# A change to a kernel

A Trainium2 kernel in raw Bass. Each change is traced through the code before it is run; then its result is given, and at the end why.

## The inputs

From the reference program:

~~~python
D_MODEL = 1024
BATCH = 1
SEQ = 256
DEPTH = 2
EPS = 1e-6
GLA_HEADS = 4
GLA_DK = 128
GLA_DV = 256
GLA_GATE_RANK = 16
GLA_GATE_TAU = 16.0
GLA_CHUNK = 64
GLA_PROJ = GLA_HEADS * (2 * GLA_DK + 2 * GLA_DV) + GLA_GATE_RANK
SWA_HEADS = 16
SWA_KV_HEADS = 4
SWA_GROUP = SWA_HEADS // SWA_KV_HEADS
SWA_HEAD_DIM = 64
SWA_WINDOW = 128
SWA_BLOCK = 128
ROT_DIM = SWA_HEAD_DIM // 4
ROPE_THETA = 500000.0
PEER_HEADS = 8
PEER_N_KEYS = 128
PEER_EXPERTS = PEER_N_KEYS * PEER_N_KEYS
PEER_TOPK = 16
PEER_QDIM = 256
PEER_BLOCK = 128
DEPTH_2 = 1
RET_HEADS = 4
RET_DK = 256
RET_DV = 256
RET_CHUNK = 128
MLA_HEADS = 8
MLA_NOPE = 128
MLA_ROPE = 64
MLA_V = 128
MLA_Q_LORA = 384
MLA_KV_LORA = 256
ATTN_BLOCK = 128
ROPE_THETA_2 = 10000.0
N_GROUPS = 4
EXPERTS_PER_GROUP = 8
TOP_K = 2
D_EXPERT = 256
RET_QK_W = RET_HEADS * RET_DK
RET_V_W = RET_HEADS * RET_DV
MLA_V_W = MLA_HEADS * MLA_V
IN_W = sum(SPLITS)
_drawn_inputs = setup_inputs
def setup_inputs(seed=0):
    out = dict(first_inputs(seed))
    for name, value in second_inputs(seed + 1).items():
        if name != "x":
            out[name + "_2"] = value
    return out
def setup_inputs(seed=0):
    import zlib
    import numpy as np
    out = dict(_drawn_inputs(seed))
    spreads = {}
    factors = {'norm_g': 3.077,
     'gla_b_g2': 3.75,
     'gla_norm_g': 5.56,
     'kv_mod_b': 4.792,
     'kv_norm_g': 8.0,
     'swa_sinks': 6.986,
     'norm1_2': 7.397,
     'norm2_2': 4.484,
     'q_norm_2': 8.0,
     'kv_norm_2': 8.0,
     'b_grp_2': 8.0,
     'b_exp_2': 6.089,
     'final_norm_2': 2.844}
    for name, (base, spread) in spreads.items():
        noise = np.random.default_rng([zlib.crc32(name.encode()), seed]).standard_normal(out[name].shape)
        drawn = base * np.exp(spread * noise) if base else spread * noise
        out[name] = __import__('jax').numpy.asarray(drawn.astype(out[name].dtype))
    for name, factor in factors.items():
        out[name] = (out[name] * factor).astype(out[name].dtype)
    return out
~~~

## The kernel

This version passes the check below. Parts that the changes do not touch are left out, as marked.

~~~python
from contextlib import ExitStack
import numpy as np
import concourse.bass as bass
from concourse import mybir
F32 = mybir.dt.float32
F32R = mybir.dt.float32r
I32 = mybir.dt.int32
U32 = mybir.dt.uint32
ALU = mybir.AluOpType
ACT = mybir.ActivationFunctionType
AX = mybir.AxisListType
P = 128
D = 1024
T = 256
DC = D // P
TT = T // P
EPS = 1e-6
GH, GDV, GC = 4, 256, 64
# ... lines 19 to 28 left out
LOW = -3.0e38
# ... lines 30 to 40 left out
STREAM = [
    ("mod", 40),
    ("gla_gl", 1), ("gla_q", 4), ("gla_k", 4), ("gla_v", 8), ("gla_og", 8), ("gla_out", 8),
# ... lines 44 to 52 left out
VECS = [("mod_b", 160), ("ng0a", 8), ("ng0b", 8), ("ng1a", 8), ("ng1b", 8), ("kvg", 8), ("fing", 8), ("n1", 8),
        ("n2", 8), ("fin2", 8), ("gla_b", 4), ("gla_ng", 2), ("qn", 3), ("kvn", 2), ("c", 8), ("c2", 8),
# ... lines 55 to 133 left out
def block_program(nc, stream, vecs, xin, pos, wg2, subk, consts, consts_g, consts_s, consts2, out):
    ctx = ExitStack()
    with ctx:
        def sb(name, shape, dt=F32):
            return ctx.enter_context(nc.sbuf_tensor(name, shape, dt))
# ... lines 139 to 163 left out
        bank = [ctx.enter_context(nc.psum_tensor(f"bank{i}", [P, 512], F32)) for i in range(8)]
        def V(name):
            return vec[:, VO[name][0]:VO[name][1]]
# ... lines 167 to 182 left out
        def sem(name):
            if name not in sems:
                sems[name] = ctx.enter_context(nc.semaphore(name))
            return sems[name]
        counts = {}
        def signal(name):
            counts[name] = counts.get(name, 0) + 1
            return sem(name)
        def signalled(name):
            return counts[name]
# ... lines 193 to 208 left out
        def open_tile(name):
            n = tile_no[name] = len(tile_no)
            return bank[n % 4]
        def tile_of(name):
            return bank[tile_no[name] % 4]
        def full_sem(name):
            return full[tile_no[name] % 4]
        def filled(name):
            return tile_no[name] // 4 + 1
        def free_sem(name):
            return free[tile_no[name] % 4]
        def freed(name):
            return tile_no[name] // 4 + 2
# ... lines 222 to 294 left out
            return landed[(MO[name][0] + k) % RING]
        def landed_at(name, k):
            return 16 * ((MO[name][0] + k) // RING + 1)
        def square_sum_pe(pe, u, c):
            pe.wait_ge(sem("norm_squares"), squared(u, c))
            last = c == DC - 1
            mm = pe.matmul(bank[7][:, 0:T], ones, hT[:, c, :], start=(c == 0), stop=last)
            if u == "mid":
                pe.wait_ge(sem("mid_squares"), c + 1)
# ... lines 304 to 312 stand in the diff
                square_sum_pe(pe, u, c)
        def norm_pe(pe, u, src, n):
            pe.wait_ge(sem(f"{u}_squares"), 1)
            t = open_tile(f"n{u}_ss")
            pe.wait_ge(free_sem(f"n{u}_ss"), freed(f"n{u}_ss") - 1)
# ... lines 318 to 324 stand in the diff
            pe.wait_ge(free_sem(tile), freed(tile) - 1)
# ... lines 326 to 331 stand in the diff
            mm.then_inc(full_sem(tile), 1)
        def project_tokens(pe, name, src, tile, halves):
            for nh in range(halves):
                t = []
                for a in range(TT):
                    b = open_tile(f"{tile}{nh}{a}")
                    pe.wait_ge(free_sem(f"{tile}{nh}{a}"), freed(f"{tile}{nh}{a}") - 1)
                    t.append(b)
                for kp in range(4):
                    w = slot(name, nh * 4 + kp)
                    pe.wait_ge(landed_sem(name, nh * 4 + kp), landed_at(name, nh * 4 + kp))
                    for q in range(2):
                        for a in range(TT):
                            k = 2 * kp + q
                            mm = pe.matmul(t[a][:, :], src[:, k, a * P:(a + 1) * P], w[:, q * 512:(q + 1) * 512],
# ... lines 347 to 349 left out
                            if k == DC - 1:
                                mm.then_inc(full_sem(f"{tile}{nh}{a}"), 1)
# ... lines 352 to 369 left out
        def gla_pe(pe):
            project(pe, "gla_gl", 0, hT, "g_gl", fresh="0a")
            for h in range(GH):
                project(pe, "gla_q", h, hT, f"g_q{h}")
            pe.wait_ge(free_sem("g_gl"), freed("g_gl"))
            for h in range(GH):
# ... lines 376 to 378 left out
            for h in range(GH):
                project(pe, "gla_k", h, hT, f"g_k{h}")
            project_tokens(pe, "gla_v", hT, "g_v", 2)
            for c in range(8):
                project(pe, "gla_og", c, hT, f"g_og{c}")
            pe.wait_ge(sem("g_kd"), 1)
            for h in range(GH):
# ... lines 386 to 391 left out
            for h in range(GH):
# ... lines 393 to 398 left out
            for n in range(NCH):
                b, cs = n // 2, slice(n * GC, (n + 1) * GC)
                for h in range(GH):
                    if n == 0:
                        pe.wait_ge(free_sem(f"g_s{h}"), freed(f"g_s{h}"))
                    else:
                        pe.wait_ge(sem("g_state"), GH * (n - 1) + h + 1)
                    for e in range(2):
                        vs = slice(h * GDV + e * P, h * GDV + (e + 1) * P)
                        o = bank[4 + h][:, e * T + n * GC:e * T + (n + 1) * GC]
# ... lines 409 to 414 left out
                for h in range(GH if n < NCH - 1 else 0):
                    if n == 0:
                        pe.wait_ge(free_sem(f"g_kt{h}"), freed(f"g_kt{h}"))
                    ps = slice((n % 2) * GC, (n % 2 + 1) * GC)
                    t = open_tile(f"g_u{n}{h}")
                    pe.wait_ge(free_sem(f"g_u{n}{h}"), freed(f"g_u{n}{h}") - 1)
                    pe.matmul(t[:, 0:GDV], G.kt[ps, h, b, :], G.v[ps, b, h * GDV:(h + 1) * GDV],
                                         start=True, stop=True).then_inc(full_sem(f"g_u{n}{h}"), 1)
            for h in range(GH):
                pe.wait_ge(sem("g_sq"), h + 1)
                t = open_tile(f"g_ss{h}")
                pe.wait_ge(free_sem(f"g_ss{h}"), freed(f"g_ss{h}") - 1)
# ... lines 427 to 434 stand in the diff
                project(pe, f"peer{l}_q", j, hT, f"{n}_q{j}", fresh=f"{l}b" if j == 0 else None)
            pe.wait_ge(sem(f"{n}_subk"), 16)
            for a in range(TT):
                for h in range(PH):
                    pe.wait_ge(free_sem(f"{n}_q{2 * h + 1}"), freed(f"{n}_q{2 * h + 1}"))
                    if h == 0:
                        pe.wait_ge(free_sem(f"{n}_q15"), freed(f"{n}_q15"))
                    t = open_tile(f"{n}_s{a}{h}")
                    pe.wait_ge(free_sem(f"{n}_s{a}{h}"), freed(f"{n}_s{a}{h}") - 1)
# ... lines 444 to 464 left out
            with pe.Fori(0, T // TURN) as it:
                for k in range(GROUPS):
# ... lines 467 to 472 left out
                    for s in range(4 * k, 4 * k + 4):
                        mm = pe.matmul(bank[4 + k][:, (s % 4) * P:(s % 4 + 1) * P], hot2[:, s, :].bitcast(F32),
# ... lines 475 to 484 left out
        def up_pe(pe, l, first, last):
            n = f"p{l}"
            with pe.Fori(first // 4, last // 4) as it:
                for k in range(4):
                    for j in range(2):
# ... lines 490 to 492 left out
                        for q in range(4):
                            ws = slice(q * P, (q + 1) * P)
                            for i, (wp, hp) in enumerate(((0, 0), (0, 1), (1, 0))):
                                mm = pe.matmul(bank[k][:, 0:T], w[:, wp, ws], h_parts[:, hp, 4 * j + q, :],
# ... lines 497 to 501 left out
        def down_pe(pe, l):
            n = f"p{l}"
            for b in range(4, 8):
                pe.matmul(bank[b][:, 0:384], C("cols")[0:1, 5:6].broadcast_to([1, P]), cst[0:1, 0:384],
                          start=True, stop=False, skip_group_check=True)
                pe.matmul(bank[b][:, 384:512], C("cols")[0:1, 5:6].broadcast_to([1, P]), cst[0:1, 0:P],
                          start=False, stop=False, skip_group_check=True)
            with pe.Fori(0, NK // 8) as it:
                for k in range(8):
                    for e in range(2):
# ... lines 512 to 516 left out
                        for a in range(TT):
                            for ap, wp in ((0, 0), (0, 1), (1, 0)):
                                mm = pe.matmul(bank[4 + 2 * a + e][:, :], a_parts[:, k % 2, ap, a * P:(a + 1) * P],
                                               w[:, wp, :], start=False, stop=False, skip_group_check=True)
                        mm.then_inc(sem(f"{n}_parts_free"), 1)
                    if k % 2:
                        m = k // 2
                        pe.wait_ge(sem(f"{n}_part"), it * 4 + (m + 2))
                        column(pe, bank[0][:, bass.ds(it * 4 + m, 1)], hT[:, 4 + (m + 3) % 4, 0:P]).then_inc(sem(f"{n}_summed"), 1)
            pe.wait_ge(sem(f"{n}_part"), 2 + NK // 2)
            column(pe, bank[0][:, NK // 2:NK // 2 + 1], hT[:, 7, 0:P]).then_inc(sem(f"{n}_sum"), 1)
# ... lines 528 to 560 left out
        def swa_pe(pe):
            for k in range(4):
                project(pe, "kv_k", k, hT, f"kv_k{k}", fresh="kv" if k == 0 else None)
# ... lines 564 to 570 left out
            for c in range(DC):
                project(pe, "swa_q", c, S.h, f"w_q{c}", fresh="1a" if c == 0 else None)
# ... lines 573 to 589 left out
            project_norm(pe, "swa_out", A.o, "w_out", "1b")
        def mix_pe(pe):
            for name in ("q", "k"):
                for c in range(8):
                    project(pe, f"ret_{name}", c, hT, f"r_{name}{c}", fresh="2a" if name == "q" and c == 0 else None)
            project_tokens(pe, "ret_v", hT, "r_v", 2)
            for c in range(8):
                project(pe, "ret_g", c, hT, f"r_g{c}")
            for c in range(3):
                project(pe, "mla_cq", c, hT, f"m_cq{c}")
            for c in range(2):
                project(pe, "mla_ckv", c, hT, f"m_ckv{c}")
            project(pe, "mla_kpe", 0, hT, "m_kpe")
            for c in range(8):
                project(pe, "gate_r", c, hT, f"r_gate{c}")
            for c in range(8):
                project(pe, "gate_m", c, hT, f"m_gate{c}")
# ... lines 607 to 643 left out
            for c in range(DC):
                project(pe, "ret_o", c, M.y, f"r_o{c}")
# ... lines 646 to 672 left out
            for nh in range(2):
                w = slot("mla_uv", nh)
                pe.wait_ge(landed_sem("mla_uv", nh), landed_at("mla_uv", nh))
                for a in range(TT):
                    t = open_tile(f"m_v{nh}{a}")
                    pe.wait_ge(free_sem(f"m_v{nh}{a}"), freed(f"m_v{nh}{a}") - 1)
# ... lines 679 to 683 left out
                    mm.then_inc(full_sem(f"m_v{nh}{a}"), 1)
# ... lines 685 to 700 left out
            for c in range(DC):
                project(pe, "mla_o", c, A.o, f"m_out{c}")
            pe.wait_ge(sem("merged"), 1)
            project_norm(pe, "mix_out", M.mg, "mix", "2b")
        def moe_pe(pe):
# ... lines 706 to 727 left out
            for e in range(NE // 2):
                t = open_tile(f"e_b{e}")
                pe.wait_ge(free_sem(f"e_b{e}"), freed(f"e_b{e}") - 1)
                for k in range(2):
                    mm = pe.matmul(t[:, k * T:(k + 1) * T], cst[0:NE, 2 * e + k:2 * e + k + 1].broadcast_to([NE, P]),
# ... lines 733 to 738 left out
            def up(e_par, k, step):
                for m in range(2):
                    for f in range(2):
                        for j in range(2):
# ... lines 743 to 745 left out
                            for q in range(4):
                                for i, (wp, hp) in enumerate(((0, 0), (0, 1), (1, 0))):
                                    mm = pe.matmul(bank[2 * e_par + m][:, f * T:(f + 1) * T],
# ... lines 749 to 754 left out
            def down(k, step, hidden, start=False, stop=False):
                pe.wait_ge(sem("e_hlow"), hidden)
                for f in range(2):
                    for e in range(2):
# ... lines 759 to 761 left out
                        for a in range(TT):
                            for i, (ap, wp) in enumerate(((0, 0), (0, 1), (1, 0))):
                                mm = pe.matmul(bank[4 + 2 * a + e][:, :], a_parts[:, ap, f, a * P:(a + 1) * P],
# ... lines 765 to 786 left out
        G, R, A, S, M, E, B, G2 = (Bag() for _ in range(8))
        G2.r2 = None
        ph = Place()
        G.gl = ph(T)
        G.wg2 = ph(4 * P)
        G.cst = ph(NCG)
        G.q = ph(GH * T).rearrange("p (h t) -> p h t", h=GH)
        G.k = ph(GH * T).rearrange("p (h t) -> p h t", h=GH)
        G.kd = ph(GH * T).rearrange("p (h t) -> p h t", h=GH)
        G.z = ph(GH * T).rearrange("p (h t) -> p h t", h=GH)
        G.b = ph(GH * T).rearrange("p (h t) -> p h t", h=GH)
        G.e = ph(GH * T).rearrange("p (h t) -> p h t", h=GH)
        G.e2 = ph(GH * T).rearrange("p (h t) -> p h t", h=GH)
        G.dec = ph(GH * NCH).rearrange("p (h n) -> p h n", h=GH)
        G.v = ph(2 * D).rearrange("p (a n) -> p a n", a=2)
        G.kt = ph(GH * T).rearrange("p (h b k) -> p h b k", h=GH, b=2)
        G.sm = ph(GH * T).rearrange("p (h t) -> p h t", h=GH)
        G.st = ph(GH * 2 * GDV).rearrange("p (h s e) -> p h s e", h=GH, s=2)
        G.sq = ph(4 * T).rearrange("p (h e t) -> p h e t", h=2, e=2)
        G.r = ph(GH * T).rearrange("p (h t) -> p h t", h=GH)
        G.og = ph(8 * T).rearrange("p (c t) -> p c t", c=8)
        G.o = ph(8 * T).rearrange("p (c t) -> p c t", c=8)
# ... lines 809 to 896 left out
        def squares_act(act, u, tile=None):
            for c in range(DC):
                if tile is not None:
                    act.wait_ge(free_sem(f"{tile}{c}"), freed(f"{tile}{c}"))
                act.activation(hT[:, c, :], xT[:, c, :], ACT.Square).then_inc(sem("norm_squares"), 1)
                if u == "mid":
                    act.activation(M.sq2[:, c, :], xT[:, c, :], ACT.Square, scale=V("fing")[:, c:c + 1])\
                       .then_inc(sem("mid_squares"), 1)
        def root_act(act, u, r):
# ... lines 906 to 909 left out
            else:
                act.wait_ge(sem("square_sum"), NORMS.index(u) + 1)
                act.activation(r, bank[7][:, 0:T], ACT.Ln, scale=1.0 / D, bias=eps_col).then_inc(signal("norm_ln"), 1)
            act.wait_ge(sem("norm_ln"), signalled("norm_ln"))
            act.activation(r, r, ACT.Exp, scale=-0.5).then_inc(sem("norm_root"), 1)
        def shift_act(act, u, shifts, dst=None):
            dst = hT if dst is None else dst
# ... lines 917 to 919 left out
        def copy_act(act, dst, name, src=None, func=ACT.Copy):
            act.wait_ge(full_sem(name), filled(name))
            t = tile_of(name)
            act.activation(dst, t[:, 0:T] if src is None else src(t), func).then_inc(free_sem(name), 1)
            act.wait_ge(free_sem(name), freed(name))
        def mod_act(act):
            act.activation(cact[:, 0:8], V("c"), ACT.Sigmoid).then_inc(signal("csig"), 1)
            act.wait_ge(sem("csig"), signalled("csig"))
            act.activation(cact[:, 8:16], V("c2"), ACT.Sigmoid).then_inc(signal("csig"), 1)
            act.wait_ge(sem("csig"), signalled("csig"))
        def rope_act(act):
            act.wait_ge(sem("rope_args"), 1)
            act.activation(rope_c[:, :], rope_c[:, :], ACT.Sin).then_inc(signal("rope_sin"), 1)
            act.wait_ge(sem("rope_sin"), signalled("rope_sin"))
            act.activation(rope_s[:, :], rope_s[:, :], ACT.Sin).then_inc(signal("rope_sin"), 1)
            act.wait_ge(sem("rope_sin"), signalled("rope_sin"))
        def gla_act(act):
            copy_act(act, G.gl, "g_gl")
            for h in range(GH):
# ... lines 939 to 956 stand in the diff
                act.wait_ge(sem("g_o"), h + 1)
                if h >= 2:
                    act.wait_ge(free_sem(f"g_ss{h - 2}"), freed(f"g_ss{h - 2}"))
                act.activation(G.sq[:, h % 2, :, :], bank[4 + h][:, :].rearrange("p (e t) -> p e t", e=2),
                                         ACT.Square).then_inc(signal("g_sq"), 1)
                act.wait_ge(sem("g_sq"), signalled("g_sq"))
            root_act(act, "g", G.r)
        def peer_act(act, l):
            n = f"p{l}"
            for j in range(16):
                copy_act(act, R.q[:, j, :], f"{n}_q{j}")
            for a in range(TT):
                for h in range(PH):
                    copy_act(act, R.s[:, a, 2 * h:2 * h + 2, :], f"{n}_s{a}{h}",
# ... lines 971 to 980 left out
            def gelu(i, k, count):
                act.wait_ge(sem(f"{n}_half_free"), HALVES + count)
                act.activation(W[:, i, :], bank[k][:, 0:T], ACT.Gelu).then_inc(sem(f"{n}_gelu"), 1)
# ... lines 984 to 1003 left out
            with act.Fori(0, T // TURN) as it:
                for i, k in enumerate(SCALED_G):
# ... lines 1006 to 1009 left out
                    for s in range(4 * k, 4 * k + 4):
                        tok = bass.ds(it * TURN + s, 1)
                        ins = act.activation(hot1[:, s, :], hot1[:, s, :], ACT.Relu, scale=mean[:, 3, tok],
                                             bias=route[:, 2, tok])
                    ins.then_inc(sem(f"{n}_scaled_hot"), 1)
# ... lines 1015 to 1034 left out
        def back_act(act, n):
            act.wait_ge(sem(f"{n}_sum"), 1)
            for a in range(4):
                act.activation(B.y[:, a, :], bank[4 + a][:, :], ACT.Copy).then_inc(signal(f"{n}_ysb"), 1)
                act.wait_ge(sem(f"{n}_ysb"), signalled(f"{n}_ysb"))
        def attention_act(act, n, heads):
            for h in range(heads):
                for b, cols in ((0, slice(0, P)), (1, slice(P, 3 * P))):
                    if h == 0 and b == 0:
                        act.wait_ge(sem(f"{n}_max"), 1)
                    ins = act.activation(A.p[:, h, cols], A.p[:, h, cols], ACT.Exp, bias=A.x[:, b, h:h + 1],
                                         accum_out=A.l[:, b, h:h + 1])
                ins.then_inc(signal(f"{n}_exp"), 1)
                act.wait_ge(sem(f"{n}_exp"), signalled(f"{n}_exp"))
        def attention_copies_act(act, n, heads):
            for h in range(heads):
                copy_act(act, A.pt[:, h % 2, :], f"{n}_pt{h}", lambda t: t[:, 0:384])
        def swa_act(act):
            for k in range(4):
                copy_act(act, S.k[:, k, :], f"kv_k{k}")
            for a in range(TT):
                copy_act(act, S.v[:, a, :], f"kv_v0{a}", lambda t: t[:, :])
            for c in range(DC):
                copy_act(act, S.q[:, c, :], f"w_q{c}")
# ... lines 1059 to 1063 left out
        def mix_act(act):
            for c in range(8):
                copy_act(act, M.q[:, c, :], f"r_q{c}")
            for c in range(8):
                copy_act(act, M.k[:, c, :], f"r_k{c}")
            for nh in range(2):
                for a in range(TT):
                    copy_act(act, M.v[:, a, nh * 512:(nh + 1) * 512], f"r_v{nh}{a}", lambda t: t[:, :])
            for c in range(8):
                copy_act(act, M.g[:, c, :], f"r_g{c}", func=ACT.Silu)
            for c in range(3):
                copy_act(act, M.cq[:, c, :], f"m_cq{c}")
            for c in range(2):
                copy_act(act, M.ckv[:, c, :], f"m_ckv{c}")
            copy_act(act, M.kp[:, 0, :], "m_kpe")
            act.activation(M.sqc, M.cq, ACT.Square).then_inc(sem("cq_squares"), 1)
            act.activation(M.sqk, M.ckv, ACT.Square).then_inc(sem("ckv_squares"), 1)
            for c in range(8):
                copy_act(act, M.gr[:, c, :], f"r_gate{c}", func=ACT.Sigmoid)
            for c in range(8):
                copy_act(act, M.gm[:, c, :], f"m_gate{c}", func=ACT.Sigmoid)
            for h in range(RH):
                copy_act(act, M.y[:, 2 * h:2 * h + 2, :], f"r_y{h}", lambda t: t[:, :].rearrange("p (e t) -> p e t", e=2))
# ... lines 1087 to 1093 left out
            for i in range(12):
                copy_act(act, M.qn[:, i, :] if i < 8 else M.qp[:, i - 8, :], f"m_q{i}")
            for i in range(8):
                copy_act(act, M.kn[:, i, :], f"m_k{i}")
            for nh in range(2):
                for a in range(TT):
                    copy_act(act, M.vm[:, a, nh * 512:(nh + 1) * 512], f"m_v{nh}{a}", lambda t: t[:, :])
# ... lines 1101 to 1105 left out
        def moe_act(act):
# ... lines 1107 to 1112 left out
            copy_act(act, E.gt[0:NE, :], "e_gt", lambda t: t[0:NE, 0:T])
            for e in range(NE // 2):
                copy_act(act, E.gb[:, 2 * e:2 * e + 2, :], f"e_b{e}", lambda t: t[:, :].rearrange("p (e t) -> p e t", e=2))
# ... lines 1116 to 1124 left out
            def silu(par, up_halves):
                act.wait_ge(sem("e_half_free"), up_halves)
                act.activation(E.sa[:, par, :], bank[2 * par][:, :], ACT.Silu).then_inc(sem("e_silu"), 1)
# ... lines 1128 to 1151 left out
        def _(act):
            for dst, src in ((vec[:, :], vecs), (cst[:, :], consts), (xT[:, :, :], xin.rearrange("c p t -> p c t")),
                             (G.z.rearrange("p h t -> p (h t)")[:, 0:T].bitcast(I32), pos), (G.wg2[0:RANK, :], wg2),
                             (G.cst, consts_g)):
                act.dma_start(dst, src).then_inc(sem("loaded"), 16)
# ... lines 1157 to 1163 left out
            squares_act(act, "0b", "g_out")
# ... lines 1165 to 1197 left out
            dve.tensor_tensor(t, r, r, ALU.mult).then_inc(signal("dve_step"), 1)
            dve.wait_ge(sem("dve_step"), signalled("dve_step"))
            dve.scalar_tensor_tensor(t, t, -0.5, m, ALU.mult, ALU.mult).then_inc(signal("dve_step"), 1)
            dve.wait_ge(sem("dve_step"), signalled("dve_step"))
            dve.scalar_tensor_tensor(r, t, 1.5, r, ALU.add, ALU.mult).then_inc(signal("dve_step"), 1)
            dve.wait_ge(sem("dve_step"), signalled("dve_step"))
        def inv_root_dve(dve, u, r, t, tiles, width):
            for i, tile in enumerate(tiles):
                dve.wait_ge(full_sem(tile), filled(tile))
# ... lines 1207 to 1209 left out
        def norm_root_dve(dve, u):
            dve.wait_ge(sem("norm_ln"), ROOTS.index(u) + 1)
            mean_dve(dve, 0, bank[7][:, 0:T], D, signal("dve_step"), signalled("dve_step"))
            root_dve(dve, u, rs[:, :], hT[:, DC - 1, :])
        def scale_dve(dve, gains, name, dst=None, r=None):
            dst, r = hT if dst is None else dst, rs[:, :] if r is None else r
# ... lines 1216 to 1218 left out
        def norm_mid_dve(dve):
            norm_root_dve(dve, "mid")
            r1, r2 = rs[:, :], M.r[:, 0, :]
            dve.tensor_tensor(M.r[:, 1, :], r1, r1, ALU.mult).then_inc(signal("dve_step"), 1)
            dve.wait_ge(sem("dve_step"), signalled("dve_step"))
            dve.tensor_tensor(M.r[:, 1, :], bank[6][:, 0:T], M.r[:, 1, :], ALU.mult).then_inc(signal("dve_step"), 1)
            dve.wait_ge(sem("dve_step"), signalled("dve_step"))
# ... lines 1226 to 1228 left out
            for c in range(DC):
                dve.scalar_tensor_tensor(xT[:, c, :], xT[:, c, :], V("fing")[:, c:c + 1], r1, ALU.mult, ALU.mult)\
                   .then_inc(signal("dve_step"), 1)
                dve.wait_ge(sem("dve_step"), signalled("dve_step"))
# ... lines 1233 to 1236 left out
            dve.tensor_copy(h_parts[:, 0, :, :], hT[:, :, :]).then_inc(signal("dve_step"), 1)
            dve.wait_ge(sem("dve_step"), signalled("dve_step"))
            dve.tensor_tensor(h_parts[:, 1, :, :], hT[:, :, :], h_parts[:, 0, :, :].bitcast(F32), ALU.subtract).then_inc(sem(f"{n}_hparts"), 1)
        def update_dve(dve, tile, gate):
            for c in range(DC):
                dve.wait_ge(full_sem(f"{tile}{c}"), filled(f"{tile}{c}"))
# ... lines 1243 to 1248 left out
                dve.tensor_scalar(tmp, r, lim, step, op, ALU.mult).then_inc(signal("dve_step"), 1)
                dve.wait_ge(sem("dve_step"), signalled("dve_step"))
                dve.tensor_tensor(r, r, tmp, ALU.add).then_inc(signal("dve_step"), 1)
                dve.wait_ge(sem("dve_step"), signalled("dve_step"))
            dve.tensor_scalar(r, r, PI_IN, -PI_IN, ALU.min, ALU.max).then_inc(signal("dve_step"), 1)
            dve.wait_ge(sem("dve_step"), signalled("dve_step"))
        def mod_dve(dve):
# ... lines 1256 to 1259 left out
            dve.wait_ge(full_sem("mod"), filled("mod"))
            t = tile_of("mod")
            dve.tensor_tensor(modv[:, 0:40], t[:, 0:40], V("mod_b")[:, 0:40], ALU.add).then_inc(free_sem("mod"), 1)
# ... lines 1263 to 1268 left out
            dve.tensor_copy(ang, posi).then_inc(signal("dve_step"), 1)
            dve.wait_ge(sem("dve_step"), signalled("dve_step"))
            dve.tensor_scalar(ang, ang, inv, None, ALU.mult).then_inc(signal("dve_step"), 1)
            dve.wait_ge(sem("dve_step"), signalled("dve_step"))
            dve.tensor_scalar(k.bitcast(I32), ang, 1.0 / TWO_PI, None, ALU.mult).then_inc(signal("dve_step"), 1)
            dve.wait_ge(sem("dve_step"), signalled("dve_step"))
            dve.tensor_copy(kf, k.bitcast(I32)).then_inc(signal("dve_step"), 1)
            dve.wait_ge(sem("dve_step"), signalled("dve_step"))
            for c in (C1, C2, C3):
                dve.scalar_tensor_tensor(ang, kf, -c, ang, ALU.mult, ALU.add).then_inc(signal("dve_step"), 1)
                dve.wait_ge(sem("dve_step"), signalled("dve_step"))
            wrap(dve, ang, kf)
            dve.tensor_scalar(rope_s[:, :], ang, 1.0, None, ALU.mult).then_inc(signal("dve_step"), 1)
            dve.wait_ge(sem("dve_step"), signalled("dve_step"))
            dve.tensor_scalar(rope_c[:, :], ang, TWO_PI / 4, None, ALU.add).then_inc(signal("dve_step"), 1)
            dve.wait_ge(sem("dve_step"), signalled("dve_step"))
# ... lines 1285 to 1287 left out
            dve.tensor_scalar(rope_s[:, :], rope_s[:, :], sign, None, ALU.mult).then_inc(signal("dve_step"), 1)
            dve.wait_ge(sem("dve_step"), signalled("dve_step"))
        def gains_dve(dve, which):
            for i, g, at in which:
                dve.scalar_tensor_tensor(gain[:, i, :], modv[:, at:at + 8], 1.0, V(g), ALU.add, ALU.mult).then_inc(signal("dve_step"), 1)
            dve.wait_ge(sem("dve_step"), signalled("dve_step"))
        def products_dve(dve):
            c_b = cact[:, 0:8].unsqueeze(2).broadcast_to([P, DC, P])
# ... lines 1296 to 1304 left out
            dve.tensor_scalar(k, x, 1.0 / LN2, None, ALU.mult).then_inc(signal("dve_step"), 1)
            dve.wait_ge(sem("dve_step"), signalled("dve_step"))
            dve.tensor_copy(tmp2, k).then_inc(signal("dve_step"), 1)
            dve.wait_ge(sem("dve_step"), signalled("dve_step"))
            dve.scalar_tensor_tensor(x, tmp2, -LN2_HI, x, ALU.mult, ALU.add).then_inc(signal("dve_step"), 1)
            dve.wait_ge(sem("dve_step"), signalled("dve_step"))
            dve.scalar_tensor_tensor(x, tmp2, -LN2_LO, x, ALU.mult, ALU.add).then_inc(signal("dve_step"), 1)
            dve.wait_ge(sem("dve_step"), signalled("dve_step"))
            dve.tensor_scalar(k, tmp2, 127.0, None, ALU.add).then_inc(signal("dve_step"), 1)
            dve.wait_ge(sem("dve_step"), signalled("dve_step"))
            dve.tensor_scalar(k, k, 23, None, ALU.logical_shift_left).then_inc(signal("dve_step"), 1)
            dve.wait_ge(sem("dve_step"), signalled("dve_step"))
# ... lines 1317 to 1319 left out
            dve.tensor_scalar(dst, x, c[8], None, ALU.mult).then_inc(signal("dve_step"), 1)
            dve.wait_ge(sem("dve_step"), signalled("dve_step"))
            for i in range(7, 0, -1):
                dve.scalar_tensor_tensor(dst, dst, c[i], x, ALU.add, ALU.mult).then_inc(signal("dve_step"), 1)
                dve.wait_ge(sem("dve_step"), signalled("dve_step"))
            dve.scalar_tensor_tensor(dst, dst, 1.0, tmp, ALU.add, ALU.mult).then_inc(signal("dve_step"), 1)
            dve.wait_ge(sem("dve_step"), signalled("dve_step"))
        def gla_dve(dve):
            for h in range(GH):
                dve.wait_ge(full_sem(f"g_z{h}"), filled(f"g_z{h}"))
                t = tile_of(f"g_z{h}")
                dve.tensor_scalar(G.z[:, h, :], t[:, 0:T], V("gla_b")[:, h:h + 1], None, ALU.add).then_inc(free_sem(f"g_z{h}"), 1)
# ... lines 1332 to 1335 left out
            dve.scalar_tensor_tensor(G.z, G.z, 0.0, G.e, ALU.min, ALU.add).then_inc(signal("dve_step"), 1)
            dve.wait_ge(sem("dve_step"), signalled("dve_step"))
            for h in range(GH):
                dve.tensor_tensor_scan(G.b[:, h, :], G.cst[:, P:P + T], G.z[:, h, :], 0.0, ALU.mult, ALU.add).then_inc(signal("dve_step"), 1)
                dve.wait_ge(sem("dve_step"), signalled("dve_step"))
            dve.tensor_scalar(G.b, G.b, 1.0 / TAU, -87.0, ALU.mult, ALU.max).then_inc(signal("dve_step"), 1)
            dve.wait_ge(sem("dve_step"), signalled("dve_step"))
            exp_dve(dve, G.z, G.b, G.e, G.e2)
            dve.reciprocal(G.e, G.z).then_inc(signal("dve_step"), 1)
            dve.wait_ge(sem("dve_step"), signalled("dve_step"))
            dve.wait_ge(free_sem("g_k3"), freed("g_k3"))
            dve.tensor_tensor(G.k, G.k, G.e, ALU.mult).then_inc(signal("g_kq"), 1)
            dve.wait_ge(sem("g_kq"), signalled("g_kq"))
            k4 = G.k.rearrange("p h (n c) -> p (h n) c", c=GC)
            kd4 = G.kd.rearrange("p h (n c) -> p (h n) c", c=GC)
            z4 = G.z.rearrange("p h (n c) -> p (h n) c", c=GC)
            dve.tensor_copy(G.dec.rearrange("p h n -> p (h n)"), z4[:, :, GC - 1]).then_inc(signal("dve_step"), 1)
            dve.wait_ge(sem("dve_step"), signalled("dve_step"))
            dve.tensor_tensor(kd4, k4, z4[:, :, GC - 1:GC].broadcast_to([P, GH * NCH, GC]), ALU.mult).then_inc(signal("g_kd"), 1)
# ... lines 1355 to 1363 stand in the diff
                dve.tensor_tensor(G.sm[:, h, :].rearrange("p (b t) -> p b t", b=2),
# ... lines 1365 to 1370 stand in the diff
                    t = tile_of(f"g_u{n}{h}")
                    new = G.st[:, h, (n + 1) % 2, :]
                    if n == 0:
                        ins = dve.tensor_copy(new, t[:, 0:GDV])
                    else:
                        ins = dve.scalar_tensor_tensor(new, G.st[:, h, n % 2, :], G.dec[:, h, n:n + 1], t[:, 0:GDV],
                                                       ALU.mult, ALU.add)
# ... lines 1378 to 1391 stand in the diff
            iota16 = iota[:, 0:TOPK]
            parts_dve(dve, n, f"{l}b")
            for a in range(TT):
                v, ix, ixf = R.v[:, a], R.ix[:, a].bitcast(U32), R.ixf[:, a]
                for g in range(16):
                    if g % 2 == 0:
                        dve.wait_ge(free_sem(f"{n}_s{a}{g // 2}"), freed(f"{n}_s{a}{g // 2}"))
                    ins = dve.max(v[:, g, 0:8], R.s[:, a, g, :])
                ins.then_inc(signal("dve_step"), 1)
                dve.wait_ge(sem("dve_step"), signalled("dve_step"))
                for g in range(16):
                    dve.max_index(ix[:, g, 0:8], v[:, g, 0:8], R.s[:, a, g, :])
                    ins = dve.match_replace(R.s2[:, g, :], v[:, g, 0:8], R.s[:, a, g, :], LOW)
                ins.then_inc(signal("dve_step"), 1)
                dve.wait_ge(sem("dve_step"), signalled("dve_step"))
                for g in range(16):
                    ins = dve.max(v[:, g, 8:16], R.s2[:, g, :])
                ins.then_inc(signal("dve_step"), 1)
                dve.wait_ge(sem("dve_step"), signalled("dve_step"))
                for g in range(16):
                    ins = dve.max_index(ix[:, g, 8:16], v[:, g, 8:16], R.s2[:, g, :])
                ins.then_inc(signal("dve_step"), 1)
                dve.wait_ge(sem("dve_step"), signalled("dve_step"))
# ... lines 1415 to 1421 left out
                dve.tensor_tensor(c4, v4[:, :, 0, :].unsqueeze(3).broadcast_to([P, PH, TOPK, TOPK]),
                                             v4[:, :, 1, :].unsqueeze(2).broadcast_to([P, PH, TOPK, TOPK]), ALU.add).then_inc(signal("dve_step"), 1)
# ... lines 1424 to 1427 left out
                for h in range(PH):
                    ins = dve.max(R.cs[:, h, 0:8], R.cand[:, h, :])
                ins.then_inc(signal("dve_step"), 1)
                dve.wait_ge(sem("dve_step"), signalled("dve_step"))
                for h in range(PH):
                    dve.max_index(ci[:, h, 0:8], R.cs[:, h, 0:8], R.cand[:, h, :])
                    ins = dve.match_replace(R.cand2[:, h, :], R.cs[:, h, 0:8], R.cand[:, h, :], LOW)
                ins.then_inc(signal("dve_step"), 1)
                dve.wait_ge(sem("dve_step"), signalled("dve_step"))
                for h in range(PH):
                    ins = dve.max(R.cs[:, h, 8:16], R.cand2[:, h, :])
                ins.then_inc(signal("dve_step"), 1)
                dve.wait_ge(sem("dve_step"), signalled("dve_step"))
                for h in range(PH):
                    ins = dve.max_index(ci[:, h, 8:16], R.cs[:, h, 8:16], R.cand2[:, h, :])
                ins.then_inc(signal("dve_step"), 1)
# ... lines 1444 to 1446 left out
                dve.tensor_tensor(R.cs, R.cs, R.sum[:, 0:8].unsqueeze(2).broadcast_to([P, PH, TOPK]),
# ... lines 1448 to 1458 left out
                for f, (rank, wide) in enumerate(((R.caf, R.cand), (R.cbf, R.cand2))):
                    w3 = wide.rearrange("p h (k x) -> p (h k) x", x=TOPK)
                    w4 = wide.rearrange("p h (k x) -> p h k x", x=TOPK)
                    dve.tensor_tensor(w3, rank.unsqueeze(2).broadcast_to([P, P, TOPK]),
                                                 iota16.unsqueeze(1).broadcast_to([P, P, TOPK]), ALU.is_equal).then_inc(signal("dve_step"), 1)
                    dve.wait_ge(sem("dve_step"), signalled("dve_step"))
                    dve.tensor_tensor(w4, w4, i4[:, :, f, :].unsqueeze(2).broadcast_to(
# ... lines 1466 to 1474 left out
                dve.tensor_tensor(R.pick[:, a, 2, :].rearrange("p (h k) -> p h k", h=PH), R.cs,
                                            R.sum[:, 8:16].unsqueeze(2).broadcast_to([P, PH, TOPK]), ALU.mult).then_inc(signal(f"{n}_picked"), 1)
                dve.wait_ge(sem(f"{n}_picked"), signalled(f"{n}_picked"))
            for a in range(TT):
                dve.wait_ge(full_sem(f"{n}_rt{a}"), filled(f"{n}_rt{a}"))
# ... lines 1480 to 1485 left out
            def apply_tables(it, k):
                dve.wait_ge(sem(f"{n}_hot_free"), it * GROUPS + (GROUPS + k + 1))
                part = W[:, :, bass.ds(it * TURN + 4 * k, 4)]
                dve.tensor_tensor(part, part, bank[4 + k][:, :].rearrange("p (t i) -> p i t", t=4),
                                  ALU.mult).then_inc(sem(f"{n}_table_free"), 1)
            def ones2(it, k):
                dve.wait_ge(sem(f"{n}_hot_free"), it * GROUPS + (k + 1))
                dve.tensor_tensor(hot2[:, 4 * k:4 * k + 4, :], iota.unsqueeze(1).broadcast_to([P, 4, P]),
                                  route[:, 1, bass.ds(it * TURN + 4 * k, 4)].unsqueeze(2).broadcast_to([P, 4, P]),
                                  ALU.is_equal).then_inc(sem(f"{n}_hot2"), 1)
            def picked(it):
# ... lines 1497 to 1499 left out
                dve.scalar_tensor_tensor(part, part, 0.0, route[:, 2, bass.ds(it * TURN + 4 * k, 4)].unsqueeze(2)
                                         .broadcast_to([P, 4, P]), ALU.is_equal, ALU.mult).then_inc(sem(f"{n}_picked_hot"), 1)
# ... lines 1502 to 1532 left out
            first_b = cact[:, 0:8].unsqueeze(2).broadcast_to([P, DC, P])
            rest_b = cact[:, 8 * l:8 * l + 8].unsqueeze(2).broadcast_to([P, DC, P])
# ... lines 1535 to 1541 left out
            dve.tensor_tensor(modv[:, lo:hi], bank[0][:, 1:1 + hi - lo], V("mod_b")[:, lo:hi], ALU.add).then_inc(sem(f"{n}_mods"), 1)
# ... lines 1543 to 1546 left out
        def attention_dve(dve, n, heads, scale, mask, sinks, outp):
            for h in range(heads):
                dve.wait_ge(full_sem(f"{n}_s{h}"), filled(f"{n}_s{h}"))
# ... lines 1550 to 1556 left out
            if sinks is not None:
                sk = sinks.unsqueeze(1).broadcast_to([P, 2, heads])
# ... lines 1559 to 1569 left out
            if sinks is not None:
# ... lines 1571 to 1575 left out
            for h in range(heads):
                for b, cols in ((0, slice(0, P)), (1, slice(P, 3 * P))):
                    ins = dve.tensor_scalar(A.p[:, h, cols], A.p[:, h, cols], A.l[:, b, h:h + 1], None, ALU.mult)
                ins.then_inc(signal(f"{n}_p"), 1)
                dve.wait_ge(sem(f"{n}_p"), signalled(f"{n}_p"))
            for h in range(heads):
                dve.wait_ge(full_sem(f"{n}_o{h}"), filled(f"{n}_o{h}"))
# ... lines 1583 to 1585 left out
        def rotate_dve(dve, x, tile, cos, sin, tmp, name):
            dve.wait_ge(full_sem(tile), filled(tile))
# ... lines 1588 to 1594 left out
        def swa_dve(dve):
# ... lines 1596 to 1603 left out
            attention_dve(dve, "w", SH, SHD ** -0.5, S.mask, V("sinks"), outp)
            update_dve(dve, "w_out", mod(64 + 16))
        def mix_dve(dve):
            dve.wait_ge(sem("loaded2"), 16)
            c2 = lambda name: M.cst[:, C2O[name][0]:C2O[name][1]]
            cosb = c2("rcos").unsqueeze(1).broadcast_to([P, RH, T])
            sinb = c2("rsin").unsqueeze(1).broadcast_to([P, RH, T])
# ... lines 1611 to 1629 left out
            for h in range(RH):
                dve.wait_ge(full_sem(f"r_s{h}"), filled(f"r_s{h}"))
# ... lines 1632 to 1635 left out
            for h in range(RH):
                dve.wait_ge(full_sem(f"r_mean{h}"), filled(f"r_mean{h}"))
                t = tile_of(f"r_mean{h}")
                y = M.y[:, 2 * h:2 * h + 2, :]
                dve.scalar_tensor_tensor(y, t[:, 0:T].unsqueeze(1).broadcast_to([P, 2, T]), -1.0 / 256, y,
# ... lines 1641 to 1652 left out
            for c in range(3):
                dve.scalar_tensor_tensor(M.cq[:, c, :], M.cq[:, c, :], V("qn")[:, c:c + 1], rs[:, :],
# ... lines 1655 to 1657 left out
            for c in range(2):
                dve.scalar_tensor_tensor(M.ckv[:, c, :], M.ckv[:, c, :], V("kvn")[:, c:c + 1], G2.r2,
                                                   ALU.mult, ALU.mult).then_inc(signal("m_ckvn"), 1)
                dve.wait_ge(sem("m_ckvn"), signalled("m_ckvn"))
            for c in range(DC):
                dve.wait_ge(full_sem(f"r_o{c}"), filled(f"r_o{c}"))
# ... lines 1664 to 1676 left out
            for c in range(DC):
                dve.wait_ge(full_sem(f"m_out{c}"), filled(f"m_out{c}"))
# ... lines 1679 to 1684 left out
        def moe_dve(dve):
# ... lines 1686 to 1688 left out
            for a in range(TT):
                dve.wait_ge(full_sem(f"e_l{a}"), filled(f"e_l{a}"))
                t = tile_of(f"e_l{a}")
                dve.tensor_tensor(E.l[:, a, :], t[:, 0:NG + NE], V("rb"), ALU.add).then_inc(free_sem(f"e_l{a}"), 1)
# ... lines 1693 to 1696 left out
            def top(src):
                for a in range(TT):
                    ins = dve.max(E.m8[:, a, :], src[:, a, :])
                ins.then_inc(signal("dve_step"), 1)
                dve.wait_ge(sem("dve_step"), signalled("dve_step"))
                for a in range(TT):
                    ins = dve.max_index(i8[:, a, :], E.m8[:, a, :], src[:, a, :])
                ins.then_inc(signal("dve_step"), 1)
# ... lines 1705 to 1707 left out
            def iota_b(k):
                return iota[:, 0:k].unsqueeze(1).broadcast_to([P, TT, k])
            def bc(ap, k):
                return ap.broadcast_to([P, TT, k])
# ... lines 1712 to 1718 left out
            dve.tensor_tensor(t4, l4, E.oh.unsqueeze(3).broadcast_to([P, TT, NG, EG]), ALU.mult).then_inc(signal("dve_step"), 1)
# ... lines 1720 to 1742 left out
            dve.tensor_tensor(E.gate.rearrange("p a (g e) -> p a g e", g=NG),
                                        E.oh.unsqueeze(3).broadcast_to([P, TT, NG, EG]),
                                        E.ew.unsqueeze(2).broadcast_to([P, TT, NG, EG]), ALU.mult).then_inc(signal("e_gate"), 1)
# ... lines 1746 to 1756 left out
            def hidden(par, e, count):
                dve.wait_ge(sem("e_silu"), count)
                dve.tensor_tensor(E.hp[:, par, :], E.sa[:, par, :], bank[2 * par + 1][:, :], ALU.mult)\
                   .then_inc(sem("e_prod"), 1)
                dve.wait_ge(sem("e_prod"), count)
                dve.tensor_tensor(E.hid[:, par, :, :], E.hp[:, par, :].rearrange("p (f t) -> p f t", f=2),
                                  E.gb[:, e, :].broadcast_to([P, 2, T]), ALU.mult)\
# ... lines 1764 to 1866 left out
def layout(x):
# ... lines 1868 to 1920 left out
    V = {"mod_b": cols(x["mod_b"][0], x["kv_mod_b"], x["mod_b"][1], x["b_ada_2"]), "ng0a": cols(x["norm_g"][0, 0]),
# ... lines 1922 to 1948 left out
~~~

## The check

Each version is built for the chip and then run in the instruction-level simulator with its race detector on. The run must end, and the outputs must be finite and agree with the reference within bounds. A version can fail by a data race, a semaphore race, a deadlock, NaN or inf, wrong values, a read of memory that it has not written, or a refusal by the build. The simulator fills memory that was never written with NaN and refuses most reads of bytes that still belong to an earlier tile.

## Change 1, to the kernel above

~~~diff
--- before.py
+++ after.py
@@ -304,9 +304,9 @@
                 mm = pe.matmul(bank[6][:, 0:T], ones, M.sq2[:, c, :], start=(c == 0), stop=last)
             if last:
                 mm.then_inc(sem("square_sum"), 1)
-        def project_norm(pe, name, src, tile, u):
+        def project_norm(pe, name, src, tile, u, made=None):
             for c in range(DC):
-                project(pe, name, c, src, f"{tile}{c}")
+                project(pe, name, c, src, f"{tile}{c}", made=made if c == 0 else None)
                 if c >= 2:
                     square_sum_pe(pe, u, c - 2)
             for c in (DC - 2, DC - 1):
@@ -318,7 +318,7 @@
             for k in range(n):
                 mm = pe.matmul(t[:, 0:T], ones, src[:, k, :], start=(k == 0), stop=(k == n - 1))
             mm.then_inc(full_sem(f"n{u}_ss"), 1)
-        def project(pe, name, k, src, tile, n=DC, fresh=None):
+        def project(pe, name, k, src, tile, n=DC, fresh=None, made=None):
             w = slot(name, k)
             pe.wait_ge(landed_sem(name, k), landed_at(name, k))
             t = open_tile(tile)
@@ -326,6 +326,8 @@
             for q in range(n):
                 if fresh is not None:
                     pe.wait_ge(sem("norm_result"), results(fresh, q))
+                if made is not None:
+                    pe.wait_ge(*made(q))
                 mm = pe.matmul(t[:, 0:T], w[:, q * P:(q + 1) * P], src[:, q, :], start=(q == 0), stop=(q == n - 1))
                 if q == 0 and name != "gla_gl":
                     mm.then_inc(ring_free, 1)
@@ -427,8 +429,7 @@
                 for e in range(2):
                     mm = pe.matmul(t[:, 0:T], ones, G.sq[:, h % 2, e, :], start=(e == 0), stop=(e == 1))
                 mm.then_inc(full_sem(f"g_ss{h}"), 1)
-            pe.wait_ge(sem("g_y"), 1)
-            project_norm(pe, "gla_out", G.o, "g_out", "0b")
+            project_norm(pe, "gla_out", G.o, "g_out", "0b", lambda q: (sem("g_y"), q // 2 + 1))
         def peer_pe(pe, l):
             n = f"p{l}"
             for j in range(16):
@@ -939,18 +940,16 @@
                 copy_act(act, G.q[:, h, :], f"g_q{h}")
             for h in range(GH):
                 copy_act(act, G.k[:, h, :], f"g_k{h}")
-            for nh in range(2):
-                for a in range(TT):
-                    copy_act(act, G.v[:, a, nh * 512:(nh + 1) * 512], f"g_v{nh}{a}", lambda t: t[:, :])
-            for c in range(8):
-                copy_act(act, G.og[:, c, :], f"g_og{c}")
             act.wait_ge(sem("g_abs"), 1)
             act.activation(G.e, G.e, ACT.Sigmoid, scale=-1.0).then_inc(signal("g_act"), 1)
             act.wait_ge(sem("g_act"), signalled("g_act"))
             act.activation(G.e, G.e, ACT.Ln).then_inc(signal("g_ln"), 1)
             act.wait_ge(sem("g_ln"), signalled("g_ln"))
-            act.activation(G.o, G.og, ACT.Sigmoid).then_inc(signal("g_sig"), 1)
-            act.wait_ge(sem("g_sig"), signalled("g_sig"))
+            for nh in range(2):
+                for a in range(TT):
+                    copy_act(act, G.v[:, a, nh * 512:(nh + 1) * 512], f"g_v{nh}{a}", lambda t: t[:, :])
+            for c in range(8):
+                copy_act(act, G.og[:, c, :], f"g_og{c}", func=ACT.Silu)
             for h in range(GH):
                 copy_act(act, G.kt[:, h, :, :], f"g_kt{h}", lambda t: t[:, 0:T].rearrange("p (b k) -> p b k", b=2))
             for h in range(GH):
@@ -1355,9 +1354,6 @@
             dve.wait_ge(sem("g_kd"), signalled("g_kd"))
             dve.scalar_tensor_tensor(G.q, G.q, float(P) ** -0.5, G.z, ALU.mult, ALU.mult).then_inc(signal("g_kq"), 1)
             dve.wait_ge(sem("g_kq"), signalled("g_kq"))
-            dve.wait_ge(sem("g_sig"), 1)
-            dve.tensor_tensor(G.og, G.og, G.o, ALU.mult).then_inc(signal("dve_step"), 1)
-            dve.wait_ge(sem("dve_step"), signalled("dve_step"))
             for h in range(GH):
                 dve.wait_ge(full_sem(f"g_s{h}"), filled(f"g_s{h}"))
                 t = tile_of(f"g_s{h}")
@@ -1365,6 +1361,12 @@
                                                t[:, 0:T].rearrange("p (b t) -> p b t", b=2),
                                                G.cst[:, 0:P].unsqueeze(1).broadcast_to([P, 2, P]), ALU.mult).then_inc(free_sem(f"g_s{h}"), 1)
                 dve.wait_ge(free_sem(f"g_s{h}"), freed(f"g_s{h}"))
+            og4 = G.og.rearrange("p (h e) t -> p h e t", e=2)
+            dve.wait_ge(free_sem("g_og6"), freed("g_og6"))
+            dve.wait_ge(free_sem("g_og7"), freed("g_og7"))
+            for e in range(2):
+                dve.tensor_scalar(og4[:, :, e, :], og4[:, :, e, :], V("gla_ng")[:, e:e + 1], None, ALU.mult)\
+                   .then_inc(signal("dve_step"), 1)
             for n in range(NCH - 1):
                 for h in range(GH):
                     dve.wait_ge(full_sem(f"g_u{n}{h}"), filled(f"g_u{n}{h}"))
@@ -1378,14 +1380,16 @@
                     ins.then_inc(free_sem(f"g_u{n}{h}"), 1)
                     dve.wait_ge(free_sem(f"g_u{n}{h}"), freed(f"g_u{n}{h}"))
                     dve.sem_inc(sem("g_state"), 1)
+            dve.wait_ge(sem("dve_step"), signalled("dve_step"))
+            for h in range(GH):
+                dve.wait_ge(sem("g_sq"), h + 1)
+                ins = dve.tensor_tensor(G.o[:, 2 * h:2 * h + 2, :], bank[4 + h][:, :].rearrange("p (e t) -> p e t", e=2),
+                                        G.og[:, 2 * h:2 * h + 2, :], ALU.mult)
+            ins.then_inc(signal("dve_step"), 1)
             inv_root_dve(dve, "g", G.r, G.e2, [f"g_ss{h}" for h in range(GH)], GDV)
             for h in range(GH):
-                for e in range(2):
-                    dve.scalar_tensor_tensor(G.o[:, 2 * h + e, :], bank[4 + h][:, e * T:(e + 1) * T],
-                                                        V("gla_ng")[:, e:e + 1], G.r[:, h, :], ALU.mult, ALU.mult).then_inc(signal("dve_step"), 1)
-                    dve.wait_ge(sem("dve_step"), signalled("dve_step"))
-            dve.tensor_tensor(G.o, G.o, G.og, ALU.mult).then_inc(signal("g_y"), 1)
-            dve.wait_ge(sem("g_y"), signalled("g_y"))
+                dve.tensor_tensor(G.o[:, 2 * h:2 * h + 2, :], G.o[:, 2 * h:2 * h + 2, :],
+                                  G.r[:, h:h + 1, :].broadcast_to([P, 2, T]), ALU.mult).then_inc(signal("g_y"), 1)
             update_dve(dve, "g_out", mod(16))
         def peer_dve(dve, l):
             n = f"p{l}"
~~~

### Trace

1. The diff, hunk by hunk.
   - `project_norm` gains `made` and hands it to `project` only for `c == 0`.
   - `project` gains `made` and waits on `made(q)` before matmul q.
   - `gla_pe`: the single wait on `g_y` >= 1 becomes (`g_y`, q // 2 + 1) for q = 0..7 of the first output chunk.
   - `gla_act`: the copies of `g_v` and `g_og` move behind the Sigmoid and Ln on `G.e`. The `g_og` copy takes `ACT.Silu`. The Sigmoid into `G.o` and semaphore `g_sig` go.
   - `gla_dve`: the `g_sig` wait and the multiply `G.og * G.o` go.
   - `gla_dve`: after the `g_s` tiles come waits on `g_og6` and `g_og7`, then two in-place gain multiplies of `G.og`.
   - `gla_dve` tail: a `dve_step` wait, four `g_sq` waits with products of banks 4..7 and `G.og` into `G.o`, then `inv_root_dve`, then four multiplies by `G.r`, each raising `g_y`.

2. `made` in `project`. For q = 0..7 the thresholds are 1,1,2,2,3,3,4,4. DVE raises `g_y` once per h = 0..3, each after writing chunks 2h and 2h+1, so matmul q reads a chunk that its threshold covers. At c = 1..7 no wait is made, but the PE queue has already passed `g_y` >= 4. `pe.wait_ge(*made(q))` unpacks a pair of semaphore and value. This closes if DVE reaches those increments.

3. ACT order. Do the delayed `g_v` copies stall PE in a circle? PE issues `g_gl`, `g_q`, the z tiles of lines 376 to 378, `g_k`, then `g_v`. ACT now waits on `g_abs` after the four `g_k` copies. `g_abs` comes from DVE, whose inputs are the `g_z` tiles, and DVE's first act is `dve.wait_ge(full_sem(f"g_z{h}"), ...)`. PE fills these before `g_k`, while ACT drains `g_q` and `g_k`. PE may hold for a `g_v` tile's release until ACT returns from Ln, but neither `g_abs` nor the two activations need a `g_v` tile. DVE goes on to `g_kd`, which needs `G.k`, already copied. PE's wait on `g_kd` follows `g_og`, drained by ACT without DVE. No cycle here.

4. Silu. og * sigmoid(og) is Silu(og), and the function already serves `r_g` in `mix_act`. The source is fp32 PSUM and the destination fp32 SBUF, which ScalarE may read and write. No printed line now needs `g_sig`. The former use of `G.o` as scratch is gone, and its first write becomes the DVE product.

5. Gain multiplies. `copy_act` ends each copy with `act.wait_ge(free_sem(name), freed(name))`, so `g_og7` freed means that copies 0..6 have completed too. `og4` maps chunk 2h+e to [h, e]; column e of `gla_ng` is the gain of that half of a 256-wide head. The two multiplies touch disjoint halves. Both raise `dve_step`, and `dve.wait_ge(sem("dve_step"), signalled("dve_step"))` after the state loop waits for both before `G.og` is read. The Trainium skill's VectorE page says that same-engine reads after writes need a semaphore, and this one has it.

6. State loop. Trips n = 0..2 consume `g_u{n}{h}` and raise `g_state` to 12. PE's trip n waits on `GH * (n - 1) + h + 1`, so n = 3, h = 3 asks for 12. Nothing in the loop depends on the new multiplies. `g_o` can then reach 4, as ACT's unchanged wait needs.

7. PSUM reads of the products. DVE reads bank 4+h after `g_sq` >= h + 1, raised by ACT's Square of that bank on completion. ACT may by then read bank 4+h+1, a different bank. The PSUM page's collision rule concerns the same bank and quadrant, so no two engines meet on a bank here. One PSUM input and one SBUF input are legal for VectorE.

8. Can all four `g_sq` waits be met? ACT's lines around `G.sq`, kept by the change, are:
   `act.wait_ge(sem("g_o"), h + 1)`
   `if h >= 2:`
   `act.wait_ge(free_sem(f"g_ss{h - 2}"), freed(f"g_ss{h - 2}"))`
   By hand: h = 0 and h = 1 run with no tile wait, so `g_sq` becomes 1, then 2. PE sums `G.sq[:, 0]` into `g_ss0` and `G.sq[:, 1]` into `g_ss1`, raising their `full_sem`. At h = 2 ACT waits for `g_ss0` to be freed, since `G.sq` has two slots and h % 2 = 0 is reused.

9. Who frees `g_ss0`? The reader is DVE, in `inv_root_dve(dve, "g", G.r, G.e2, [f"g_ss{h}" for h in range(GH)], GDV)`, which begins with `dve.wait_ge(full_sem(tile), filled(tile))`. Lines 1207 to 1209, which would show the increment, are left out. Another printed user of `G.r`, ACT's `root_act(act, "g", G.r)`, stands after the whole h loop on ACT and could not release ACT's own h = 2 wait. PE only fills the tile, and GpSimd cannot read PSUM by the PSUM page. So the release belongs to DVE's `inv_root_dve`.

10. Could the threshold be met without that release? `freed` is tile_no // 4 + 2, and PE opens a tile at `freed - 1`. A bank's count therefore stands at `freed - 1` until this tile itself is released, and a later tile on the bank needs that same release. No earlier consumer can supply it.

11. DVE's new order. For h = 0 and h = 1 `dve.wait_ge(sem("g_sq"), h + 1)` passes. At h = 2 it needs `g_sq` >= 3. That increment sits behind ACT's wait on `g_ss0` freed, and that release sits in `inv_root_dve`, after this loop in DVE's program order. DVE waits for ACT and ACT waits for DVE. Before the change DVE entered `inv_root_dve` straight after the state loop with no `g_sq` wait, so `g_ss0` was freed while ACT stood at h = 2. PE behind them holds at `g_sq` >= 3 for `g_ss2`.

12. Remaining places. The final multiplies broadcast `G.r[:, h:h + 1, :]` to [P, 2, T], matching shapes, and read `G.o`, whose last product raised `dve_step`. Whether `inv_root_dve` waits on that count depends on lines partly left out, but execution does not get that far.

13. Weighing. The fault of steps 8 to 11 does not depend on timing: two fixed program orders form a cycle at h = 2. No earlier access in the changed code was found unordered or unwritten. The one unseen point is the release inside `inv_root_dve`, and step 9 leaves no other holder for it. The forecast is a deadlock in the first GLA block, with ACT, DVE and PE all waiting.

Verdict before the run: it deadlocks (chance of passing: 3 in 100).

### Result

The version deadlocked.

~~~text
DeadlockException: Deadlock detected!
simulate(): machine quiescent with 10 timeline(s) still parked — deadlock:
  Core 0: DVE waits for ACT, ACT waits for DVE.
  The program has branches, so an instruction said to be still to come may never run.
  Core 0: DVE is stuck at I-10070 (TensorTensor, kernel.py:1386): g_sq (Sem138) is 2 and must be >= 3. ACT I-6224 (Activation, kernel.py:959) would add 1, but ACT is stuck at it; 1 more instruction would add to it.
  Core 0: ACT is stuck at I-6224 (Activation, kernel.py:959): bank_free2 (Sem111) is 12 and must be >= 13. DVE I-10074 (TensorScalarPtr, kernel.py:1192) would add 1, but comes 2 instructions after I-10070, where DVE is stuck; 87 more instructions would add to it.
  Core 0: PE is stuck at I-1364 (EventSemaphore, just before kernel.py:430): g_sq (Sem138) is 2 and must be >= 3. ACT I-6224 (Activation, kernel.py:959) would add 1, but ACT is stuck at it; 1 more instruction would add to it.
  Core 0: PL is stuck at I-9519 (TensorTensor, kernel.py:1800): p0_high (Sem204) is 0 and must be >= 1. ACT I-6369 (Activation, kernel.py:978) would add 1, but comes 93 instructions after I-6224, where ACT is stuck; 95 more instr
~~~

## Trying a fix

Steps 8 to 11 found this. DVE at I-10070 lacks `g_sq` 3, with 2; ACT at I-6224 lacks bank_free2 13, with 12; DVE I-10074 would add it. The printed message is cut. With ACT's wait kept as it is, the repair must release `g_ss0` and `g_ss1` before DVE waits for the third square.

~~~diff
--- before.py
+++ after.py
@@ -1383,9 +1383,11 @@
             dve.wait_ge(sem("dve_step"), signalled("dve_step"))
             for h in range(GH):
+                if h == 2:
+                    inv_root_dve(dve, "g", G.r, G.e2, [f"g_ss{h}" for h in range(GH)], GDV)
                 dve.wait_ge(sem("g_sq"), h + 1)
                 ins = dve.tensor_tensor(G.o[:, 2 * h:2 * h + 2, :], bank[4 + h][:, :].rearrange("p (e t) -> p e t", e=2),
                                         G.og[:, 2 * h:2 * h + 2, :], ALU.mult)
             ins.then_inc(signal("dve_step"), 1)
-            inv_root_dve(dve, "g", G.r, G.e2, [f"g_ss{h}" for h in range(GH)], GDV)
+            dve.wait_ge(sem("dve_step"), signalled("dve_step"))
             for h in range(GH):
                 dve.tensor_tensor(G.o[:, 2 * h:2 * h + 2, :], G.o[:, 2 * h:2 * h + 2, :],
~~~

Products 0 and 1 need only squares that ACT makes without a release. `inv_root_dve` then frees `g_ss0` and `g_ss1`, as in the passing version, before products 2 and 3. The new `dve_step` wait orders every product before the multiplies by `G.r`. The remaining risks are a race on `G.o` or on the `g_y` counts that the deadlock hid, or a left-out line inside `inv_root_dve`. They look small. Chance of passing: 88 in 100.

The patched version passed the check.

The run confirms that the cycle is gone; the patched version was not run on a chip. The patch cures the fault. It gives up placing products 2 and 3 before `inv_root_dve`, and adds a `dve_step` wait that no run tested alone. The cause's "must release `g_ss0` and `g_ss1` before DVE waits for the third square" asks too much: at h = 2, `g_ss{h - 2}` is `g_ss0` alone; `g_ss1` holds up the fourth.

## Why change 1 failed

The rule comes from the code: each engine's stream is in order, and two waits whose increments lie behind each other never end. A chip would hang too: the Trainium skill's page on debugging hangs lists unsatisfiable semaphore waits as a cause (not run on a chip).

In the passing kernel DVE went straight into `inv_root_dve` with no `g_sq` wait, which protected the same ACT line.

The trace in hindsight. The forecast was right, by the real cause. Steps 8 to 11 decided it and hold; step 11 named the pair of waits that the message reports, PE's wait at `g_sq` >= 3 included. Recounted: `g_state` reaches 3 × 4 = 12 and PE asks 4 × 2 + 3 + 1 = 12; the message's 12 against 13 fits step 10's `freed - 1`. Step 9 inferred the release from left-out lines of `inv_root_dve`; I-10074, at line 1192, which is left out too, confirms that it is on DVE. Step 3 rested on unseen z and `g_abs` lines, and step 7 on the unseen increments of `g_o`; the failing run got past the early ACT order, and the patched version passed. Step 12's doubt about the wait on the last product no longer applies to the patched version, which has that `dve_step` wait in a printed line.

To carry over. When a change makes an engine wait for another engine's progress earlier in its own program, check whether that progress needs an increment that the first engine issues only later, such as the release of a double buffer; for a buffer, run the loop to the first reuse. If it does, and the other engine's wait is kept as it is, that increment has to come before the first wait that depends on it.
